# A change to a kernel

A Trainium2 kernel in Tile. Each change is traced through the code before it is run; then its result is given, and at the end why.

## The inputs

From the reference program:

~~~python
D_MODEL = 1024
BATCH = 1
SEQ = 1024
DEPTH = 1
HEAD_DIM = 64
BLOCK = 128
A_Q_HEADS = 16
A_KV_HEADS = 2
A_GROUP = A_Q_HEADS // A_KV_HEADS
A_WINDOW = 128
B_PATTERNS = ((128, 1), (512, 4), (2048, 16))
B_HEADS_PER_GROUP = 8
B_HEADS = B_HEADS_PER_GROUP * len(B_PATTERNS)
A_Q_W = A_Q_HEADS * HEAD_DIM
A_KV_W = A_KV_HEADS * HEAD_DIM
B_W = B_HEADS * HEAD_DIM
B_OUT_W = B_HEADS_PER_GROUP * HEAD_DIM
IN_W = A_Q_W + 2 * A_KV_W + 3 * B_W + 2 * D_MODEL
D_FF = -(-8 * D_MODEL // (3 * 256)) * 256
ROPE_THETA = 10000.0
LN_EPS = 1e-5
DEEPNORM_ALPHA = (2 * DEPTH) ** 0.25
DEEPNORM_BETA = (8 * DEPTH) ** -0.25
NEG_INF = -1e30
kernel_name = "hybrid_swa_sink_dilated_gated_deepnorm_adaln"
_drawn_inputs = setup_inputs
def setup_inputs(seed: int = 0) -> dict:
    key = jax.random.key(seed)
    ks = jax.random.split(key, 20)
    f32 = jnp.float32
    nrm = lambda k, shape, scale: jax.random.normal(k, shape, f32) * scale
    x = jax.random.normal(ks[0], (BATCH, SEQ, D_MODEL), f32)
    c = jax.random.normal(ks[1], (BATCH, D_MODEL), f32)
    offset = jax.random.randint(ks[2], (BATCH, 1), 0, 1024, dtype=jnp.int32)
    positions = offset + jnp.arange(SEQ, dtype=jnp.int32)[None, :]
    return {
        "x": x,
        "c": c,
        "positions": positions,
        "w_ada": nrm(ks[3], (DEPTH, D_MODEL, 6 * D_MODEL), 0.1 * D_MODEL ** -0.5),
        "b_ada": nrm(ks[4], (DEPTH, 6 * D_MODEL), 0.01),
        "w_in": nrm(ks[5], (DEPTH, D_MODEL, IN_W), D_MODEL ** -0.5),
        "sinks": nrm(ks[6], (DEPTH, A_Q_HEADS), 1.0),
        "w_branch_a": nrm(ks[7], (DEPTH, A_Q_W, D_MODEL), A_Q_W ** -0.5),
        "w_branch_b": nrm(ks[8], (DEPTH, B_OUT_W, D_MODEL), B_OUT_W ** -0.5),
        "w_o": nrm(ks[9], (DEPTH, D_MODEL, D_MODEL), DEEPNORM_BETA * D_MODEL ** -0.5),
        "ln1_g": 1.0 + nrm(ks[10], (DEPTH, D_MODEL), 0.02),
        "ln1_b": nrm(ks[11], (DEPTH, D_MODEL), 0.02),
        "w_gate_up": nrm(ks[12], (DEPTH, D_MODEL, 2 * D_FF), D_MODEL ** -0.5),
        "w_down": nrm(ks[13], (DEPTH, D_FF, D_MODEL), DEEPNORM_BETA * D_FF ** -0.5),
        "ln2_g": 1.0 + nrm(ks[14], (DEPTH, D_MODEL), 0.02),
        "ln2_b": nrm(ks[15], (DEPTH, D_MODEL), 0.02),
    }
def setup_inputs(seed=0):
    import zlib
    import numpy as np
    out = dict(_drawn_inputs(seed))
    spreads = {}
    factors = {'b_ada': 7.675,
     'sinks': 8.0,
     'ln1_g': 2.804,
     'ln1_b': 2.72,
     'ln2_g': 2.873,
     'ln2_b': 2.865}
    for name, (base, spread) in spreads.items():
        noise = np.random.default_rng([zlib.crc32(name.encode()), seed]).standard_normal(out[name].shape)
        drawn = base * np.exp(spread * noise) if base else spread * noise
        out[name] = __import__('jax').numpy.asarray(drawn.astype(out[name].dtype))
    for name, factor in factors.items():
        out[name] = (out[name] * factor).astype(out[name].dtype)
    return out
~~~

## The kernel

This version passes the check below. Parts that the changes do not touch are left out, as marked.

~~~python
import math
from contextlib import ExitStack
import numpy as np
import concourse.bass as bass
import concourse.tile as tile
from concourse import mybir
from concourse._compat import with_exitstack
F32 = mybir.dt.float32
F32R = mybir.dt.float32r
I32 = mybir.dt.int32
AF = mybir.ActivationFunctionType
OP = mybir.AluOpType
PSUM = bass.MemoryType.PSUM
DRAM = bass.MemoryType.DRAM
P = 128
T = 1024
D = 1024
KC = D // P
HD = 64
NB = T // P
TH = T // 2
A_PAIRS = 8
B_PAIRS = 4
B_DIL = (1, 4, 16)
D_FF = 2816
NF = D_FF // P
ALPHA = 2.0 ** 0.25
EPS = 1e-5
NEG = -1e30
QS = HD ** -0.5
TWO_PI = (6.28125, 0.0019350051879882812, 3.0199159819567866e-07)
PI_F = 3.1415925
ROUND = 12582912.0
SWAP16 = [(i + 16) % 32 for i in range(32)]
class Weights:
    def __init__(self, nc, pool, raw_bufs=3):
        self.nc, self.pool, self.ahead = nc, pool, raw_bufs
        self.jobs, self.raws, self.done, self.sent, self.used = [], {}, [], 0, 0
        self.limit = None
    def add(self, src, kh, scale=None, dest=None):
        self.jobs.append((src, kh, scale, dest))
    def send(self):
        while self.sent < min(len(self.jobs), len(self.done) + self.ahead):
            raw = self.pool.tile([P, 512], F32, name="w_raw", tag="w_raw", bufs=self.ahead)
            self.nc.sync.dma_start(raw, self.jobs[self.sent][0])
            self.raws[self.sent] = raw
            self.sent += 1
    def step(self):
        i = len(self.done)
        if i >= (len(self.jobs) if self.limit is None else self.limit):
            return
        self.send()
        _, kh, scale, dest = self.jobs[i]
        raw = self.raws.pop(i)
        if scale is not None:
            self.nc.gpsimd.tensor_tensor(raw, raw, scale(), op=OP.mult)
        if dest is None:
            hi, lo = [self.pool.tile([P, 512], F32R, name=s, tag=s, bufs=4) for s in ("w_hi", "w_lo")]
        else:
            hi, lo = dest()
        self.nc.scalar.activation(hi, raw, AF.Copy)
        self.nc.vector.tensor_tensor(lo, raw, hi, op=OP.subtract)
        self.done.append((hi, lo, kh))
        self.send()
    def prepare(self, pieces):
        while len(self.done) < min(self.used + pieces, len(self.jobs)):
            self.step()
    def take(self, pieces):
        self.prepare(pieces)
        got = self.done[self.used:self.used + pieces]
        self.used += pieces
        kh = got[0][2]
        n = 512 // kh
        return lambda k: [got[k // kh][s][:, (k % kh) * n:(k % kh + 1) * n] for s in range(2)]
@with_exitstack
def decoder_layer(ctx: ExitStack, tc: tile.TileContext, I, out, dbg=None):
    nc = tc.nc
    dbg = dbg or {}
    const = ctx.enter_context(tc.tile_pool(name="const", bufs=1))
    wpool = ctx.enter_context(tc.tile_pool(name="wpool", bufs=2))
    bigu = ctx.enter_context(tc.tile_pool(name="bigu", bufs=8))
    dram = ctx.enter_context(tc.tile_pool(name="dram", bufs=1, space=DRAM))
    ctx.enter_context(tc.manual_schedule())
    c_raw = const.tile([P, KC], F32, name="c_raw")
    nc.sync.dma_start(c_raw, I["c"])
    b_pp = const.tile([P, 48], F32, name="b_pp")
    ident = const.tile([P, P], F32, name="ident")
    ones = const.tile([P, P], F32, name="ones")
    nc.vector.memset(ones, 1.0)
    def split(hi, lo, src):
        nc.scalar.activation(hi, src, AF.Copy)
        nc.vector.tensor_tensor(lo, src, hi, op=OP.subtract)
    c_act = const.tile([P, KC], F32, name="c_act")
    nc.scalar.activation(c_act, c_raw, AF.Exp, scale=-1.0)
# ... lines 95 to 97 left out
    def wide(name, pool, halves=(0, 1)):
        ts = {(s, t, k): pool.tile([P, 4, TH], F32R, name=f"{name}{s}{t}{k}", tag="big")
              for t in halves for k in range(2) for s in range(2)}
        return lambda s, t, k: ts[s, t, k // 4][:, k % 4]
    u = wide("u", bigu)
    gates = {}
    def mac(ps, w, m, first, last):
        nc.tensor.matmul(ps, w[0], m[0], start=first, stop=False)
        nc.tensor.matmul(ps, w[0], m[1], start=False, stop=False)
        nc.tensor.matmul(ps, w[1], m[0], start=False, stop=last)
    ws = Weights(nc, wpool)
    EARLY = 3
    def add_chunk(src, pieces, kh, scale=None, dest=None):
        for i in range(pieces):
            ws.add(src[:, i * 512:(i + 1) * 512], kh, scale, dest)
# ... lines 113 to 134 left out
    late, wd_t, pools = {}, {}, {"bigu": bigu}
    def pair_dest(store, key, pool, name):
        def dest():
            if key not in store:
                store[key] = [pools[pool(key)].tile([P, 2, D], F32R, name=name, tag="big"), 0]
            hl, c = store[key]
            store[key][1] += 1
            return hl[:, 0, c * 512:(c + 1) * 512], hl[:, 1, c * 512:(c + 1) * 512]
        return dest
    for eh in range(2):
# ... lines 145 to 147 left out
    ws.limit = len(ws.jobs)
# ... lines 149 to 155 left out
    tab = ph1.enter_context(tc.tile_pool(name="tab", bufs=1, side="right"))
    ps_pj = ph1.enter_context(tc.tile_pool(name="ps_pj", bufs=2, space=PSUM))
    ps_s = ph1.enter_context(tc.tile_pool(name="ps_s", bufs=2, space=PSUM))
    ps_t = ph1.enter_context(tc.tile_pool(name="ps_t", bufs=2, space=PSUM))
    ps_o = ph1.enter_context(tc.tile_pool(name="ps_o", bufs=2, space=PSUM))
    cos_t = tab.tile([P, T], F32, name="cos_t")
    sin_t = tab.tile([P, T], F32, name="sin_t")
    mask = tab.tile([P, 3, P], F32, name="mask")
    mask_c = tab.tile([P, P], F32, name="mask_c")
    sinks = tab.tile([P, 16], F32, name="sinks")
    freq = tab.tile([P, 3], F32, name="freq")
    oa_d = dram.tile([A_PAIRS, P, T], F32, name="oa_d")
    ob_d = dram.tile([B_PAIRS, P, T], F32, name="ob_d")
    ga_d = dram.tile([KC, P, T], F32, name="ga_d")
    st_d = dram.tile([B_PAIRS, 3, 2, 2, T], F32, name="st_d")
    wt_d = dram.tile([B_PAIRS, 3, 2, T], F32, name="wt_d")
    wa_d = dram.tile([A_PAIRS, 2, T], F32, name="wa_d")
    h_d = dram.tile([NF, P, T], F32, name="h_d")
    early = {}
    with tc.tile_pool(name="pro", bufs=2) as pro:
        wa_t, xt_t, raw_t, early_w, acc_t = {}, {}, {}, {}, {}
        on_pe = (4, 0, 0, 1, 1, 1, 1, 1)
        def fetch(j):
            wa_t[j] = pro.tile([P, KC, 2 * P], F32, name="wa", bufs=3)
            for k in (0, 4):
                nc.sync.dma_start(wa_t[j][:, k:k + 4].rearrange("p a b -> p (a b)"),
                                  I["w_ada_m"][j][:, k * 2 * P:(k + 4) * 2 * P])
            xt_t[j] = pro.tile([P, T], F32, name="xt", bufs=3)
            nc.sync.dma_start(xt_t[j], I["xT"][j])
            if j < EARLY:
                raw_t[j] = pro.tile([P, T], F32, name="e_raw", bufs=2)
                nc.sync.dma_start(raw_t[j], I["w_in"][j])
        ps_m = ps_t.tile([P, TH], F32, name="pt")
        def ada_sum(j):
            acc_t[j] = pro.tile([P, 2 * P], F32, name="acc", bufs=2)
            k0 = on_pe[j]
            nc.vector.tensor_scalar(acc_t[j], wa_t[j][:, k0], c_act[:, k0:k0 + 1], None, op0=OP.mult)
            for k in range(k0 + 1, KC):
                nc.vector.scalar_tensor_tensor(acc_t[j], wa_t[j][:, k], c_act[:, k:k + 1], acc_t[j],
                                               op0=OP.mult, op1=OP.add)
        def ada_direct(j):
            for s in range(2):
                for k in range(on_pe[j]):
                    nc.tensor.matmul(ps_m[:, 2 * j + s:2 * j + s + 1], wa_t[j][:, k, s * P:(s + 1) * P],
                                     c_act[:, k:k + 1], start=(j == 0 and s == 0 and k == 0), stop=False,
                                     skip_group_check=True)
        def ada_rest(j):
            for s in range(2):
                nc.tensor.matmul(ps_m[:, 2 * j + s:2 * j + s + 1], acc_t[j][:, s * P:(s + 1) * P], ones[:, :1],
                                 start=False, stop=(s == 1), skip_group_check=True)
        def modulate(j):
            mod = pro.tile([P, 2], F32, name="mod", bufs=3)
            nc.vector.tensor_tensor(mod, ps_m[:, 2 * j:2 * j + 2], b_pp[:, j:j + 9:8], op=OP.add)
            nc.vector.tensor_scalar(mod[:, 1:2], mod[:, 1:2], 1.0, None, op0=OP.add)
            ut = pro.tile([P, T], F32, name="ut", bufs=2)
# ... lines 211 to 218 left out
        def first_macs(j):
            todo = [(e, k) for e in range(min(j + 1, EARLY)) for k in ([j] if j > e else range(j + 1))]
            def high(e, k):
                for t in range(2):
                    for i, w in enumerate(early_w[e][k]):
                        nc.tensor.matmul(early[e][t], w, u(0, t, k), start=(k == 0 and i == 0), stop=False,
                                         skip_group_check=True)
            def low(e, k):
                for t in range(2):
                    nc.tensor.matmul(early[e][t], early_w[e][k][0], u(1, t, k), start=False, stop=(k == KC - 1),
                                     skip_group_check=True)
# ... lines 230 to 233 left out
        def table_steps():
            ang = pro.tile([P, T], F32, name="ang", bufs=1)
            pb = [ps_s.tile([P, TH], F32, name="s") for _ in range(2)]
# ... lines 237 to 242 left out
            turn = pro.tile([P, T], F32, name="turn", bufs=1)
# ... lines 244 to 257 left out
        pos_i = pro.tile([1, T], I32, name="pos_i", bufs=1)
# ... lines 259 to 262 left out
        pos_f = pro.tile([1, T], F32, name="pos_f", bufs=1)
# ... lines 264 to 268 left out
        for j in range(KC):
# ... lines 270 to 288 left out
            if j < EARLY:
                hl = [pro.tile([P, T], F32R, name=s, bufs=EARLY) for s in ("e_hi", "e_lo")]
# ... lines 291 to 293 left out
                early[j] = [pool.tile([P, TH], F32, name=("pj", "s", "po")[j]) for _ in range(2)]
# ... lines 295 to 299 left out
        for _ in tables:
            pass
    att = ph1.enter_context(tc.tile_pool(name="att", bufs=2, side="right", reuse_waits="tile"))
    mask_a, mask_b = mask[:, 0:3:2], mask[:, 1:3]
    later = []
    def soon(n, fn):
        later.append([n, fn])
    def tick():
        for x in later:
            x[0] -= 1
        for x in [x for x in later if x[0] <= 0]:
            later.remove(x)
            x[1]()
    def flush():
        while later:
            tick()
    def gemm_u(ps, w, steps=(1, 5)):
        n = 0
        for t in range(2):
            for k in range(KC):
                mac(ps[t], w(k), (u(0, t, k), u(1, t, k)), k == 0, k == KC - 1)
                if k % 2:
                    if n in steps:
                        ws.step()
                    n += 1
                    yield t if k == KC - 1 else None
    def project(e, evacuate):
        if e in early:
            ps = early.pop(e)
            for t in range(2):
                evacuate(t, ps[t])
            return
        w = ws.take(2)
        ps = [ps_pj.tile([P, TH], F32, name="pj") for _ in range(2)]
        for t in gemm_u(ps, w):
            if t is not None:
                evacuate(t, ps[t])
            yield
    def by_residue(ap, r):
        return ap.rearrange("p (j r) -> p r j", r=r)
    def residue_half(ap, r, t):
        jn = TH // r
        return ap.rearrange("p (r j) -> p r j", r=r)[:, :, t * jn:(t + 1) * jn]
    def rotary(e, r, then):
        res = att.tile([P, T], F32, name="o", bufs=4) if e == 2 else att.tile([P, T], F32, name="r", bufs=1)
        def evacuate(t, ps):
            a = att.tile([P, TH], F32, name="ra", bufs=2)
            b = att.tile([P, TH], F32, name="rb", bufs=2)
            s = slice(t * TH, (t + 1) * TH)
            nc.vector.tensor_tensor(a, ps, cos_t[:, s], op=OP.mult)
            nc.vector.stream_shuffle(b, ps, SWAP16)
            eng = nc.vector if t and e < EARLY else nc.gpsimd
            eng.tensor_tensor(b, b, sin_t[:, s], op=OP.mult)
            eng.tensor_tensor(residue_half(res, r, t), by_residue(a, r), by_residue(b, r), op=OP.add)
            if t:
                then(res)
        return project(e, evacuate)
    LO, HI = slice(0, 64), slice(64, 128)
    def q_stacks(e, r, box):
        def stack(res, h):
            own, other = ((LO, HI), (HI, LO))[h]
            q = att.tile([P, T], F32R, name="qs", bufs=4)
            nc.scalar.activation(q[own], res[own], AF.Copy)
            nc.vector.tensor_tensor(q[other], res[own], q[own], op=OP.subtract)
            box.setdefault("q", []).append(q)
        def then(res):
            for h in range(2):
                soon(2 + h + (4 if e < EARLY else 0), lambda h=h: stack(res, h))
        return rotary(e, r, then)
    def k_stacks(e, r, both, box):
        def stack(res, h):
            own, other = ((LO, HI), (HI, LO))[h]
            kh = att.tile([P, T], F32R, name="kh", bufs=4)
# ... lines 373 to 376 left out
            if both or not los:
                los.append(att.tile([P, T], F32R, name="kl", bufs=2))
# ... lines 379 to 383 left out
        def then(res):
            for h in range(2):
                soon(2 + h + (2 if e < EARLY else 0), lambda h=h: stack(res, h))
        return rotary(e, r, then)
    def values(e, r, box):
        vt = att.tile([P, T], F32, name="vt", bufs=1)
        box["v"] = v = att.tile([P, NB, P], F32, name="v", bufs=2)
        def turn(h):
            pt = ps_t.tile([P, 4, P], F32, name="pt")
            for i in range(4):
                nc.tensor.transpose(pt[:, i, :], vt[:, (4 * h + i) * P:(4 * h + i + 1) * P], ident)
            nc.vector.tensor_copy(v[:, 4 * h:4 * h + 4, :], pt)
        def evacuate(t, ps):
            nc.scalar.activation(residue_half(vt, r, t), by_residue(ps, r), AF.Copy)
            if t:
                soon(2, lambda: turn(0))
                soon(3, lambda: turn(1))
        return project(e, evacuate)
    def scores(un, qr):
        box, prev, st = un["box"], un["prev"], un["st"]
        probs = att.tile([P, 2, 2, 2, P], F32, name="probs", bufs=2)
        un["probs", qr] = probs
        khs, kls = (box["kh"], box["kl"]) if "kv" not in un else ([kv_a["kh"][un["kv"]]] * 2, [kv_a["kl"][un["kv"]]] * 2)
        pss = [ps_s.tile([P, 2, 2, P], F32, name="s") for _ in range(2)]
# ... lines 408 to 418 left out
        mx = att.tile([P, 2, 2], F32, name="mx", bufs=3)
# ... lines 420 to 429 left out
    def exponentials(un, qr):
        prev, st, probs = un["prev"], un["st"], un["probs", qr]
        for h in range(2):
            for i in range(2):
                b = 2 * qr + i
                pr = probs[:, h, i, 0 if prev(b) else 1:]
                nc.scalar.activation(pr, pr, AF.Exp, bias=st[:, 0, h, b:b + 1], accum_out=st[:, 1, h, b:b + 1])
    def slots_of(un, b0, b1):
        slots = []
        for b in range(b0, b1):
            if un["prev"](b):
                slots.append((b, b - 1))
            slots.append((b, b))
        return slots
    def turn_probs(un, qr):
        probs, half = un.pop(("probs", qr)), qr // 2
        if qr % 2 == 0:
            un["pts", half] = att.tile([P, 2, 8, P], F32, name="ptsb", bufs=2)
# ... lines 448 to 450 left out
        for h in range(2):
            if not (h and together):
                pt = ps_t.tile([P, 4, P], F32, name="pt")
# ... lines 454 to 460 left out
    def weigh(un, half):
        slots = slots_of(un, 4 * half, 4 * half + 4)
        jobs, i = [], 0
# ... lines 464 to 468 left out
        po = ps_o.tile([P, TH], F32, name="po")
        pts = un.pop(("pts", half))
        if half == 0:
            un["o"] = att.tile([P, T], F32, name="o", bufs=4)
# ... lines 473 to 479 left out
    def tok(ap, r):
        return ap.rearrange("p (r j) -> p j r", r=r)
    def nat(ap, r):
        return ap.rearrange("p (j r) -> p j r", r=r)
    def send_stats(un):
        p, g = un["b"]
        pt = ps_t.tile([P, 4, P], F32, name="pt")
        nc.tensor.transpose(pt[:32, 0, :], un["st"].rearrange("p a h b -> p (a h b)"), ident)
        sr = att.tile([32, P], F32, name="sr", bufs=2)
        nc.vector.tensor_copy(sr, pt[:32, 0, :])
        nc.sync.dma_start(st_d[p, g].rearrange("a h (b q) -> (a h b) q", q=P), sr)
    outs, sums = {}, {}
    def keep_sums(un):
        p, st = un["a"], un["st"]
        es = att.tile([P, 2, NB], F32, name="es", bufs=2)
        for h in range(2):
            nc.scalar.activation(es[:, h], st[:, 0, h], AF.Exp, bias=un["sink"](h))
        nc.vector.tensor_tensor(es, es, st[:, 1], op=OP.add)
        nc.vector.reciprocal(es, es)
        sums["es", p] = es
    def send_sums(p):
        es = sums.pop(("es", p))
        pt = ps_t.tile([P, 4, P], F32, name="pt")
        nc.tensor.transpose(pt[:16, 0, :], es.rearrange("p h b -> p (h b)"), ident)
        sr = att.tile([32, P], F32, name="sr", bufs=2)
        nc.vector.tensor_copy(sr[:16], pt[:16, 0, :])
        side(p)[0].dma_start(wa_d[p].rearrange("h (b q) -> (h b) q", q=P), sr[:16])
    def fetch_bcast(key, src):
        wb = att.tile([P, T], F32, name="wb", bufs=1) if key != A_PAIRS - 1 else att.tile([P, T], F32, name="vt", bufs=1)
        for h in range(2):
            side(key)[0].dma_start(wb[h * 64:(h + 1) * 64], src[h:h + 1].to_broadcast([64, T]))
        sums[key] = wb
    def side(p):
        return (nc.gpsimd, nc.gpsimd) if p == A_PAIRS - 1 else (nc.sync, nc.vector)
    def scale_a(p):
        o = outs.pop(p)
        side(p)[1].tensor_tensor(o, o, sums.pop(p), op=OP.mult)
        side(p)[0].dma_start(oa_d[p], o)
        if "oa" in dbg:
            nc.sync.dma_start(dbg["oa"][p], o)
    def combine_load(p):
        buf = att.tile([P, T], F32, name="cst", bufs=1)
        sums[p] = buf
        st = buf[:16, :6 * P].rearrange("p (g s q) -> p g s q", g=3, s=2)
        for g, r in enumerate(B_DIL):
            for s in range(2):
                for h in range(2):
                    src = st_d[p, g, s, h].rearrange("(r b j) -> b r j", r=r, b=NB)
                    nc.sync.dma_start(st[h * 8:(h + 1) * 8, g, s].rearrange("p (r j) -> p r j", r=r), src)
# ... lines 529 to 546 left out
    def combine_apply(p, g):
        og, o0, r = outs[p, g], outs[p, 0], B_DIL[g]
        nc.vector.tensor_tensor(og, og, sums.pop((p, g)), op=OP.mult)
        if g:
            nc.vector.tensor_tensor(nat(o0, r), nat(o0, r), tok(og, r), op=OP.add)
        if g == 2:
            nc.sync.dma_start(ob_d[p], o0)
            if "ob" in dbg:
                nc.sync.dma_start(dbg["ob"][p], o0)
# ... lines 556 to 565 left out
    def sigmoid_half(dst, ps):
        nc.scalar.activation(dst, ps, AF.Tanh, scale=0.5)
        nc.vector.tensor_scalar(dst, dst, 0.5, 0.5, op0=OP.mult, op1=OP.add)
    def stream():
# ... lines 570 to 581 left out
        for dc in tail_gates:
            g = att.tile([P, T], F32, name="r", bufs=1)
# ... lines 584 to 589 left out
    def pump(upto):
        while progress[0] < min(upto, total):
            next(flow)
            progress[0] += 1
            tick()
    def unit(n):
        return units[n] if 0 <= n < len(units) else {}
# ... lines 597 to 617 left out
    LEAD = 6
    subs = [(un, qr) for un in units for qr in range(4)]
    pump(ends[0] + LEAD + 2)
    for s in range(len(subs) + 2):
# ... lines 622 to 624 left out
        at = lambda x: pump(min(int(start + (stop - start) * (i + x) / 4), total - 1))
        if s < len(subs):
            un, qr = subs[s]
            if qr == 0:
                un["st"] = att.tile([P, 2, 2, NB], F32, name="st", bufs=3)
# ... lines 630 to 647 left out
    for _ in flow:
# ... lines 649 to 657 left out
    zp = ctx.enter_context(tc.tile_pool(name="zp", bufs=2, side="right", reuse_waits="tile"))
    misc = ctx.enter_context(tc.tile_pool(name="misc", bufs=1, side="right", reuse_waits="tile"))
    pools["low"] = low = ctx.enter_context(tc.tile_pool(name="low", bufs=6, reuse_waits="tile"))
    ph2b = ExitStack()
    mix = ph2b.enter_context(tc.tile_pool(name="mix", bufs=2, reuse_waits="tile"))
    ps2x = ExitStack()
    ps_2 = ps2x.enter_context(tc.tile_pool(name="ps_2", bufs=8, space=PSUM, reuse_waits="tile"))
    merged = [zp.tile([P, 4, T], F32, name="zt", tag="zt") for _ in range(2)]
    def mrg(dc, t):
        return merged[dc // 4][:, dc % 4, t * TH:(t + 1) * TH]
    o_src = [oa_d[p] for p in range(A_PAIRS)] + [ob_d[p] for p in range(B_PAIRS)]
    o_raws, o_sent = [], [0]
    def send_parts(upto):
        while o_sent[0] < min(upto, len(o_src)) and len(o_raws) < 2:
            raw = mix.tile([P, T], F32, name="o_raw", bufs=2)
            nc.sync.dma_start(raw, o_src[o_sent[0]])
            o_raws.append(raw)
            o_sent[0] += 1
    def o_parts(b):
        parts = []
        for k in range(4):
            send_parts(4 * b + 4)
            hl = low.tile([P, 2, T], F32R, name="o_hl", tag="big")
            split(hl[:, 0], hl[:, 1], o_raws.pop(0))
            parts.append(hl)
        return parts
    shsc = misc.tile([P, 2, KC], F32, name="shsc")
    def ada_steps():
        for m in (2, 3, 4, 5):
            acc = mix.tile([P, T], F32, name="acc", bufs=1)
            raws = {}
            for k in range(KC + 1):
                if k < KC:
                    raws[k] = mix.tile([P, T], F32, name="a_raw", bufs=2)
# ... lines 692 to 698 left out
            if m in (2, 5):
                gt = (mix if m == 2 else misc).tile([P, T], F32, name=f"gate{m}", bufs=1)
                nc.sync.dma_start(gt, I["b_ada"][:, m * D:(m + 1) * D].to_broadcast([P, D]))
                for t in range(2):
                    s = slice(t * TH, (t + 1) * TH)
                    ps = ps_2.tile([P, TH], F32, name="p2")
# ... lines 705 to 708 left out
            else:
                ps = ps_2.tile([P, TH], F32, name="p2")
# ... lines 711 to 717 left out
    def make_gate(i, *steps):
        g = mix.tile([P, T], F32, name="gt", bufs=2)
        gts[i] = g
        if i in made_early:
            nc.sync.dma_start(g, ga_d[i - 8])
            return
        ps = [ps_2.tile([P, TH], F32, name="p2") for _ in range(2)]
        for n, t in enumerate(gemm_u(ps, ws.take(2), *steps)):
            if n % 4 == 2:
                next(ada, None)
            if t is not None:
                sigmoid_half(g[:, t * TH:(t + 1) * TH], ps[t])
    def merge(b, dc, t, ps, g):
        m = mrg(dc, t)
        if b == 0:
            nc.scalar.activation(m, ps, AF.Copy)
        elif b == 1:
            nc.vector.tensor_tensor(m, m, ps, op=OP.add)
            nc.gpsimd.tensor_tensor(m, m, g[:, t * TH:(t + 1) * TH], op=OP.mult)
        else:
            tmp = mix.tile([P, TH], F32, name="gy", tag="half", bufs=4)
            nc.vector.tensor_tensor(tmp, ps, g[:, t * TH:(t + 1) * TH], op=OP.mult)
            nc.gpsimd.tensor_tensor(m, m, tmp, op=OP.add)
    mg = None
    send_parts(2)
    def split_merged(dcs):
        for dc in dcs:
            for t in range(2):
                split(mg(0, t, dc), mg(1, t, dc), mrg(dc, t))
                if "mg" in dbg:
                    nc.sync.dma_start(dbg["mg"][dc * P:(dc + 1) * P, t * TH:(t + 1) * TH], mrg(dc, t))
    for kind, i in order:
# ... lines 750 to 762 left out
        ps = [ps_2.tile([P, TH], F32, name="p2") for _ in range(2)]
        for n, (t, k) in enumerate([(t, k) for t in range(2) for k in range(4)] if dc not in (0, KC - 1) else
# ... lines 765 to 767 left out
            if n == 3:
                ws.step()
        if dc == 3:
            send_parts(len(o_src))
        for t in range(2):
            merge(b, dc, t, ps[t], gts.get(i))
# ... lines 774 to 777 left out
    for _ in ada:
        pass
    def norm_params(n):
        gb = misc.tile([P, 2, D], F32, name="gb", tag="gb")
        for i, s in enumerate("gb"):
            nc.sync.dma_start(gb[:, i], I[f"ln{n}_{s}"].to_broadcast([P, D]))
        return gb
    bst = {}
    def half_stats(tb, eh):
        if eh == 0:
            bst[tb] = misc.tile([P, 2, 6], F32, name="bst", bufs=3)
        nc.vector.bn_stats(bst[tb][:, eh], zrow(tb)[:, eh * 512:(eh + 1) * 512])
    def moments(tb):
        mv = misc.tile([P, 2], F32, name="bmv", bufs=3)
        nc.vector.bn_aggr(mv, bst.pop(tb))
        rs = misc.tile([P, 2], F32, name="brs", bufs=3)
        nc.vector.tensor_scalar(rs[:, 0:1], mv[:, 1:2], EPS, None, op0=OP.add)
        nc.scalar.activation(rs[:, 0:1], rs[:, 0:1], AF.Sqrt)
        return mv, rs
    def norm_quick(tb, gb, dst=None):
        z = zrow(tb)
        mv, rs = moments(tb)
        nc.vector.scalar_tensor_tensor(z, z, mv[:, 0:1], gb[:, 0], op0=OP.subtract, op1=OP.mult)
        nc.vector.reciprocal(rs[:, 0:1], rs[:, 0:1])
        for c in ((slice(0, D),) if dst is None else (slice(0, 512), slice(512, D))):
            nc.vector.scalar_tensor_tensor(z[:, c], z[:, c], rs[:, 0:1], gb[:, 1, c], op0=OP.mult, op1=OP.add)
            if dst is not None:
                nc.sync.dma_start(dst[tb * P:(tb + 1) * P, c], z[:, c])
    def norm_shared(tb, gb, dst):
        z = zrow(tb)
        mv, rs = moments(tb)
        nc.vector.reciprocal(rs[:, 0:1], rs[:, 0:1])
        nc.vector.scalar_tensor_tensor(rs[:, 1:2], mv[:, 0:1], -1.0, rs[:, 0:1], op0=OP.mult, op1=OP.mult)
        nc.scalar.activation(z, z, AF.Identity, bias=rs[:, 1:2], scale=rs[:, 0:1])
        def finish():
            nc.vector.tensor_tensor(z, z, gb[:, 0], op=OP.mult)
            nc.gpsimd.tensor_tensor(z, z, gb[:, 1], op=OP.add)
            nc.sync.dma_start(dst[tb * P:(tb + 1) * P], z)
        return finish
    gb1 = norm_params(1)
    zt = [zp.tile([P, 4, T], F32, name="zt", tag="zt") for _ in range(2)]
    def zrow(tb):
        return zt[tb // 4][:, tb % 4, :]
    def m_blk(k, tb):
        c = slice((tb % 4) * P, (tb % 4 + 1) * P)
        return mg(0, tb // 4, k)[:, c], mg(1, tb // 4, k)[:, c]
    xr_t, XB = {}, (4, 2)
    def fetch_x(tb, eh, pool):
        xr_t[tb, eh] = pool.tile([P, 512], F32, name="xr", tag="half" if eh == 0 else "xr", bufs=XB[eh])
        nc.sync.dma_start(xr_t[tb, eh], I["x"][tb * P:(tb + 1) * P, eh * 512:(eh + 1) * 512])
    def residual(ps, tb, eh):
        nc.vector.scalar_tensor_tensor(zrow(tb)[:, eh * 512:(eh + 1) * 512], xr_t.pop((tb, eh)), ALPHA, ps,
                                       op0=OP.mult, op1=OP.add)
    banks = [ps_2.tile([P, TH], F32, name="p2") for _ in range(NB)]
    for tb in range(XB[0]):
        fetch_x(tb, 0, mix)
    for kp in range(4):
        w = ws.take(2)
        for k2 in range(2):
            k = 2 * kp + k2
            for tb in range(NB):
                mac(banks[tb], m_blk(k, tb), w(k2), k == 0, k == KC - 1)
                if tb == 1 or (tb == 5 and k >= 2):
                    ws.step()
    for tb in range(NB):
        residual(banks[tb], tb, 0)
        if tb + XB[0] < NB:
            fetch_x(tb + XB[0], 0, mix)
    w_late = [ws.take(2) for _ in range(4)]
    ps2x.close()
    ph2b.close()
    gx = ctx.enter_context(tc.tile_pool(name="gx", bufs=2, side="right", reuse_waits="tile"))
    x2_ctx = ExitStack()
    x2p = x2_ctx.enter_context(tc.tile_pool(name="x2p", bufs=1, side="right", reuse_waits="tile"))
    ps_f = ctx.enter_context(tc.tile_pool(name="ps_f", bufs=6, space=PSUM, reuse_waits="tile"))
    ps_x = ctx.enter_context(tc.tile_pool(name="ps_x", bufs=2, space=PSUM, reuse_waits="tile"))
    lnpp = misc.tile([P, 2, KC], F32, name="lnpp")
# ... lines 855 to 857 left out
    def normalize(tb):
        z = zrow(tb)
        mv, rs = moments(tb)
        nc.vector.reciprocal(rs[:, 0:1], rs[:, 0:1])
        nc.vector.scalar_tensor_tensor(rs[:, 1:2], mv[:, 0:1], -1.0, rs[:, 0:1], op0=OP.mult, op1=OP.mult)
        nc.scalar.activation(z, z, AF.Identity, bias=rs[:, 1:2], scale=rs[:, 0:1])
    def gain(tb):
        nc.gpsimd.tensor_tensor(zrow(tb), zrow(tb), gb1[:, 0], op=OP.mult)
        nc.gpsimd.tensor_tensor(zrow(tb), zrow(tb), gb1[:, 1], op=OP.add)
    def turned(dst, t, dc):
        px = ps_x.tile([P, 4, P], F32, name="px")
        for i in range(4):
            nc.tensor.transpose(px[:, i, :], zt[t][:, i, dc * P:(dc + 1) * P], ident)
        nc.scalar.activation(dst, px.rearrange("p a b -> p (a b)"), AF.Identity,
                             bias=lnpp[:, 1, dc:dc + 1], scale=lnpp[:, 0, dc:dc + 1])
    B = {}
    def operand(name, pool):
        B[name] = [pool.tile([P, 4, TH], F32R, name=f"{name}{s}", tag="big") for s in ("h", "l")]
    def split_to(name, k, src, eng=None):
        hi, lo = B[name]
        nc.scalar.activation(hi[:, k], src, AF.Copy)
        (eng or nc.vector).tensor_tensor(lo[:, k], src, hi[:, k], op=OP.subtract)
    raw11 = low.tile([P, 4, TH], F32, name="raw11", tag="big")
    raw21 = x2p.tile([P, 4, TH], F32, name="raw21")
    def early_input(dc):
        name, raw, k = ("b11", raw11, dc) if dc < 4 else ("b21", raw21, dc - 4)
        if name not in B:
            operand(name, bigu)
        turned(raw[:, k], 0, dc)
        split_to(name, k, raw[:, k], nc.gpsimd)
    raws, sums_w, ready = {}, {}, []
    def g_load(p, both=True):
        r1 = gx.tile([P, T], F32, name="r1", bufs=2)
        nc.sync.dma_start(r1, I["w_gate_up"][p])
        r2 = None
        if both:
            r2 = gx.tile([P, T], F32, name="r2", bufs=2)
            nc.sync.dma_start(r2, I["w_gate_up"][NF + p])
        raws[p] = (r1, r2)
    H0, H1 = slice(0, 512), slice(512, 1024)
    def g_sums(p, step):
        r1, r2 = raws[p]
        tt = nc.gpsimd.tensor_tensor
        if step == 0:
            s1 = gx.tile([P, 512], F32, name="s1", bufs=1)
            s2 = gx.tile([P, 512], F32, name="s2", bufs=1)
            sums_w[p] = (s1, s2)
            tt(s1, r2[:, H0], r2[:, H1], op=OP.add)
        elif step == 1:
            tt(sums_w[p][1], sums_w[p][0], r1[:, H0], op=OP.subtract)
        elif step == 2:
            tt(r2[:, H0], r1[:, H0], r2[:, H0], op=OP.subtract)
        else:
            tt(r1[:, H1], r1[:, H1], sums_w[p][1], op=OP.subtract)
    PRODUCTS = ("b11", "b21", "t2", "t1", "t3", "b22", "t4")
    def g_source(p, i):
        r1, r2 = raws[p]
        return (lambda: r1[:, H0], lambda: r1[:, H1], lambda: sums_w[p][1], lambda: sums_w[p][0],
                lambda: r2[:, H0], lambda: r1[:, H1], lambda: r2[:, H1])[i]()
    def g_split(p, i):
        hi, lo = [wpool.tile([P, 512], F32R, name=s, tag=s, bufs=4) for s in ("w_hi", "w_lo")]
        split(hi, lo, g_source(p, i))
        ready.append((hi, lo))
    def product(ps, i, first):
        hi, lo = ready.pop(0)
        b = B[PRODUCTS[i]]
        for k in range(4):
            c = slice(k * P, (k + 1) * P)
            for n, (w, m) in enumerate(((hi, b[0]), (hi, b[1]), (lo, b[0]))):
                nc.tensor.matmul(ps, w[:, c], m[:, k], start=first and k == 0 and n == 0, stop=k == 3 and n == 2,
                                 skip_group_check=True)
    EARLY_PAIRS = 3
    INPUT_AT = {5: (2, 4, 6), 6: (1, 3, 5), 7: (2, 5)}
    input_dc = iter(range(KC))
    fetch_x(0, 1, x2p)
    fetch_x(1, 1, x2p)
    for tb in range(NB):
        half_stats(tb, 0)
        ps = ps_f.tile([P, TH], F32, name="pf")
# ... lines 937 to 940 left out
        residual(ps, tb, 1)
        if tb + 2 < NB:
            fetch_x(tb + 2, 1, x2p)
        half_stats(tb, 1)
        normalize(tb)
        if tb == 3:
            g_load(0, False)
            g_load(1, False)
        if tb in (4, 5):
            g_split(tb - 4, 0)
            g_split(tb - 4, 1)
    g_load(2, False)
    acc = {}
    for p in range(EARLY_PAIRS):
        acc[p] = [ps_f.tile([P, TH], F32, name="pf") for _ in range(2)]
    operand("t2", bigu)
    operand("t1", bigu)
    operand("t3", low)
    operand("b22", low)
    def late_input(k):
        r12, r22, t1, t2 = [x2p.tile([P, TH], F32, name=n) for n in ("r12", "r22", "rt1", "rt2")]
        turned(r12, 1, k)
        turned(r22, 1, k + 4)
        nc.vector.tensor_tensor(t1, r12, raw11[:, k], op=OP.subtract)
        nc.vector.tensor_tensor(t2, r22, t1, op=OP.subtract)
        split_to("t2", k, t2)
        split_to("t1", k, t1)
        nc.gpsimd.tensor_tensor(r12, r22, r12, op=OP.subtract)
        nc.gpsimd.tensor_tensor(raw21[:, k], raw21[:, k], t2, op=OP.subtract)
        split_to("b22", k, r22)
        split_to("t3", k, r12)
    late_input(0)
    for p in range(EARLY_PAIRS):
        for i in range(2):
            product(acc[p][i], i, True)
            if p == 0:
                g_split(2, i)
            if (p, i) in ((0, 1), (1, 0), (1, 1)):
                late_input({(0, 1): 1, (1, 0): 2, (1, 1): 3}[p, i])
            if (p, i) == (1, 0):
                g_load(0)
                g_load(1)
    operand("t4", low)
    for k in range(4):
        split_to("t4", k, raw21[:, k])
    x2_ctx.close()
    ev = ctx.enter_context(tc.tile_pool(name="ev", bufs=1, side="right", reuse_waits="tile"))
    jobs = [(p, i) for p in range(NF) for i in range(2 if p < EARLY_PAIRS else 0, 7)]
    prepared = [0]
    for step in range(3):
        g_sums(0, step)
    def g_prepare(upto):
        while prepared[0] < min(upto, len(jobs)):
            p, i = jobs[prepared[0]]
            if i == 5:
                g_sums(p, 3)
            g_split(p, i)
            prepared[0] += 1
    ws.limit = None
    groups = [3] * 6 + [4]
    hs, h_raw = {}, {}
    def h_load(f):
        h_raw[f] = gx.tile([P, T], F32, name="h_raw", tag="r1" if f % 2 else "r2", bufs=2)
        nc.sync.dma_start(h_raw[f], h_d[f])
    def h_prepare(f):
        hs[f] = pools[down_pool(f)].tile([P, 2, T], F32R, name="h", tag="big")
        split(hs[f][:, 0], hs[f][:, 1], h_raw.pop(f))
    n = 0
    for p in range(NF):
        ps = dict(zip("ab", acc.pop(p))) if p in acc else {}
        s, g = {}, [None, None]
        kept = lambda name: ev.tile([P, TH], F32, name=name)
        for i in range(7):
            if (p, i) in jobs:
                g_prepare(n + 3)
            bank = "abacaca"[i]
            if bank not in ps:
                ps[bank] = ps_f.tile([P, TH], F32, name="pf")
            if (p, i) in jobs:
                product(ps[bank], i, i in (0, 1, 3))
                n += 1
            x = ps[bank]
            if i in (0, 2, 3, 4):
                s[i] = kept(f"c{i}")
                nc.scalar.activation(s[i], x, AF.Copy)
            if i in (1, 5):
                t = i // 5
                g[t] = ev.tile([P, TH], F32, name="g", bufs=4)
                nc.vector.tensor_tensor(g[t], s[0 if i == 1 else 2], x, op=OP.add)
                nc.scalar.activation(g[t], g[t], AF.Silu)
            if i == 4:
                nc.gpsimd.tensor_tensor(s[4], s[4], s[3], op=OP.add)
            if i == 6:
                nc.vector.tensor_tensor(g[0], g[0], x, op=OP.mult)
# ... lines 1035 to 1037 left out
            if p + 1 < NF:
                if i == 2 and p + 1 not in (1,):
                    g_load(p + 1)
                if i in (3, 4, 5):
                    g_sums(p + 1, i - 3)
            else:
                if i == 1:
                    h_load(0)
                    h_load(1)
                if i in (2, 3, 4):
                    h_prepare(i - 2)
                    if i < 4:
                        h_load(i)
                    ws.step()
                    ws.step()
            if i == 6 and p < NB:
                gain(p)
    gb2 = norm_params(2)
    f0, ends, nxt = 0, [], 3
    for gi, n in enumerate(groups):
        fs = range(f0, f0 + n)
        f0 += n
        last = gi == len(groups) - 1
        todo = [] if last else list(range(f0, f0 + groups[gi + 1]))
        for f in todo[:2]:
            if f not in h_raw:
                h_load(f)
        for tb in range(NB):
            c = slice(tb * P, (tb + 1) * P)
            if todo and tb % 2 == 0 or len(todo) > 3 - tb // 2 and todo:
                f = todo.pop(0)
                h_prepare(f)
                ws.step()
                ws.step()
                if len(todo) > 1:
                    h_load(todo[1])
            for eh in range(2):
                es = slice(eh * 512, (eh + 1) * 512)
                pd = ps_f.tile([P, TH], F32, name="pf")
                for i, f in enumerate(fs):
                    wd, h = wd_t[f][0], hs[f]
                    mac(pd, (h[:, 0, c], h[:, 1, c]), (wd[:, 0, es], wd[:, 1, es]), i == 0, i == n - 1)
                z = zrow(tb)[:, es]
                nc.vector.scalar_tensor_tensor(z, z, ALPHA if gi == 0 else 1.0, pd, op0=OP.mult, op1=OP.add)
                if last:
                    half_stats(tb, eh)
                    if eh == 0 and tb:
                        ends.pop(0)()
            if last:
                if tb == NB - 1:
                    norm_quick(tb, gb2, out)
                else:
                    ends.append(norm_shared(tb, gb2, out))
def _chunks(w, kc):
    n = w.shape[1] // P
    return np.ascontiguousarray(w.reshape(kc, P, n, P).transpose(2, 1, 0, 3).reshape(n, P, kc * P))
def _layout(a):
    x = a["x"][0]
    w_in = a["w_in"][0]
    half = np.arange(HD // 2)
    perm = np.concatenate([half[:16], half[:16] + 32, half[16:], half[16:] + 32])
    def rot(w):
        return w.reshape(D, -1, HD)[:, :, perm].reshape(D, -1)
# ... lines 1101 to 1142 left out
def kernel(**inputs):
# ... lines 1144 to 1148 left out
    for name, a in arrays.items():
        a = np.ascontiguousarray(a)
        feed[f"in_{name}"] = a
        aps[name] = nc.dram_tensor(f"in_{name}", a.shape, mybir.dt.from_np(a.dtype), kind="ExternalInput").ap()
    out = nc.dram_tensor("out", (T, D), F32, kind="ExternalOutput").ap()
# ... lines 1154 to 1158 left out
~~~

## The check

Each version is built for the chip and then run in the instruction-level simulator with its race detector on. The run must end, and the outputs must be finite and agree with the reference within bounds. A version can fail by a data race, a semaphore race, a deadlock, NaN or inf, wrong values, a read of memory that it has not written, or a refusal by the build. The simulator fills memory that was never written with NaN and refuses most reads of bytes that still belong to an earlier tile. Tile gives a tile its slot at its first write; tiles of one tag take their slots in the order in which the code first writes them, while other ready work may be reordered; a deadlock over slots is found when the kernel is built.

## Change 1, to the kernel above

~~~diff
--- before.py
+++ after.py
@@ -821,9 +821,9 @@
     def m_blk(k, tb):
         c = slice((tb % 4) * P, (tb % 4 + 1) * P)
         return mg(0, tb // 4, k)[:, c], mg(1, tb // 4, k)[:, c]
-    xr_t, XB = {}, (4, 2)
+    xr_t, XB = {}, (4, 6)
     def fetch_x(tb, eh, pool):
-        xr_t[tb, eh] = pool.tile([P, 512], F32, name="xr", tag="half" if eh == 0 else "xr", bufs=XB[eh])
+        xr_t[tb, eh] = pool.tile([P, 512], F32, name="xr", tag="half" if eh == 0 else "r", bufs=XB[eh])
         nc.sync.dma_start(xr_t[tb, eh], I["x"][tb * P:(tb + 1) * P, eh * 512:(eh + 1) * 512])
     def residual(ps, tb, eh):
         nc.vector.scalar_tensor_tensor(zrow(tb)[:, eh * 512:(eh + 1) * 512], xr_t.pop((tb, eh)), ALPHA, ps,
@@ -949,46 +949,56 @@
         if tb in (4, 5):
             g_split(tb - 4, 0)
             g_split(tb - 4, 1)
-    g_load(2, False)
+        if tb == 5:
+            g_load(2, False)
+            g_load(0)
+        if tb == 6:
+            for step in range(3):
+                g_sums(0, step)
     acc = {}
     for p in range(EARLY_PAIRS):
         acc[p] = [ps_f.tile([P, TH], F32, name="pf") for _ in range(2)]
-    operand("t2", bigu)
-    operand("t1", bigu)
-    operand("t3", low)
-    operand("b22", low)
+    for name, pool in (("t2", bigu), ("t1", bigu), ("t3", low), ("b22", low)):
+        operand(name, pool)
+    raw_t2 = low.tile([P, 4, TH], F32, name="raw_t2", tag="big")
+    late = {}
     def late_input(k):
-        r12, r22, t1, t2 = [x2p.tile([P, TH], F32, name=n) for n in ("r12", "r22", "rt1", "rt2")]
+        r12, r22 = [wpool.tile([P, TH], F32, name="w_raw", tag="w_raw", bufs=3) if k == 3 else
+                    x2p.tile([P, TH], F32, name="r", tag="r", bufs=6) for _ in range(2)]
         turned(r12, 1, k)
         turned(r22, 1, k + 4)
-        nc.vector.tensor_tensor(t1, r12, raw11[:, k], op=OP.subtract)
-        nc.vector.tensor_tensor(t2, r22, t1, op=OP.subtract)
-        split_to("t2", k, t2)
-        split_to("t1", k, t1)
-        nc.gpsimd.tensor_tensor(r12, r22, r12, op=OP.subtract)
-        nc.gpsimd.tensor_tensor(raw21[:, k], raw21[:, k], t2, op=OP.subtract)
-        split_to("b22", k, r22)
-        split_to("t3", k, r12)
-    late_input(0)
-    for p in range(EARLY_PAIRS):
-        for i in range(2):
-            product(acc[p][i], i, True)
-            if p == 0:
-                g_split(2, i)
-            if (p, i) in ((0, 1), (1, 0), (1, 1)):
-                late_input({(0, 1): 1, (1, 0): 2, (1, 1): 3}[p, i])
-            if (p, i) == (1, 0):
-                g_load(0)
-                g_load(1)
-    operand("t4", low)
-    for k in range(4):
-        split_to("t4", k, raw21[:, k])
-    x2_ctx.close()
-    ev = ctx.enter_context(tc.tile_pool(name="ev", bufs=1, side="right", reuse_waits="tile"))
+        late[k] = r12, r22
+        nc.vector.tensor_tensor(raw11[:, k], r12, raw11[:, k], op=OP.subtract)
+        nc.vector.tensor_tensor(raw_t2[:, k], r22, raw11[:, k], op=OP.subtract)
+        split_to("t2", k, raw_t2[:, k])
+    def late_rest(name, k):
+        r12, r22 = late[k]
+        if name == "t1":
+            split_to("t1", k, raw11[:, k])
+            nc.gpsimd.tensor_tensor(r12, r22, r12, op=OP.subtract)
+        elif name == "t3":
+            split_to("t3", k, r12)
+            nc.gpsimd.tensor_tensor(raw21[:, k], raw21[:, k], raw_t2[:, k], op=OP.subtract)
+        elif name == "b22":
+            split_to("b22", k, r22)
+        else:
+            split_to("t4", k, raw21[:, k])
+    product(acc[0][0], 0, True)
+    g_split(2, 0)
+    product(acc[0][1], 1, True)
+    g_split(2, 1)
+    g_load(1)
+    for k, (p, i) in enumerate(((1, 0), (1, 1), (2, 0), (2, 1))):
+        late_input(k)
+        if k:
+            late_rest("t1", k - 1)
+        product(acc[p][i], i, True)
+        if k == 1:
+            g_split(0, 2)
+    late_rest("t1", 3)
+    g_split(0, 3)
     jobs = [(p, i) for p in range(NF) for i in range(2 if p < EARLY_PAIRS else 0, 7)]
-    prepared = [0]
-    for step in range(3):
-        g_sums(0, step)
+    prepared = [2]
     def g_prepare(upto):
         while prepared[0] < min(upto, len(jobs)):
             p, i = jobs[prepared[0]]
@@ -1008,10 +1018,20 @@
     n = 0
     for p in range(NF):
         ps = dict(zip("ab", acc.pop(p))) if p in acc else {}
+        if p == 1:
+            x2_ctx.close()
+            ev = ctx.enter_context(tc.tile_pool(name="ev", bufs=1, side="right", reuse_waits="tile"))
         s, g = {}, [None, None]
-        kept = lambda name: ev.tile([P, TH], F32, name=name)
+        def kept(name):
+            if p:
+                return ev.tile([P, TH], F32, name=name, bufs=4 if name == "g" else 1)
+            if not g[0]:
+                return wpool.tile([P, TH], F32, name="w_raw", tag="w_raw", bufs=3)
+            return x2p.tile([P, TH], F32, name="r", tag="r", bufs=6)
         for i in range(7):
-            if (p, i) in jobs:
+            if p == 0 and i == 2:
+                late_rest("t3", 0)
+            elif (p, i) in jobs:
                 g_prepare(n + 3)
             bank = "abacaca"[i]
             if bank not in ps:
@@ -1020,13 +1040,20 @@
                 product(ps[bank], i, i in (0, 1, 3))
                 n += 1
             x = ps[bank]
-            if i in (0, 2, 3, 4):
+            if i in (0, 2):
+                g[i // 2] = kept("g")
+                nc.scalar.activation(g[i // 2], x, AF.Copy)
+            if p == 0 and i == 2:
+                for k in range(1, 4):
+                    late_rest("t3", k)
+                operand("t4", low)
+                g_prepare(n + 2)
+            if i in (3, 4):
                 s[i] = kept(f"c{i}")
                 nc.scalar.activation(s[i], x, AF.Copy)
             if i in (1, 5):
                 t = i // 5
-                g[t] = ev.tile([P, TH], F32, name="g", bufs=4)
-                nc.vector.tensor_tensor(g[t], s[0 if i == 1 else 2], x, op=OP.add)
+                nc.vector.tensor_tensor(g[t], g[t], x, op=OP.add)
                 nc.scalar.activation(g[t], g[t], AF.Silu)
             if i == 4:
                 nc.gpsimd.tensor_tensor(s[4], s[4], s[3], op=OP.add)
@@ -1035,11 +1062,14 @@
                 nc.vector.tensor_tensor(g[1], g[1], s[4], op=OP.mult)
                 for t in range(2):
                     nc.sync.dma_start(h_d[p][:, t * TH:(t + 1) * TH], g[t])
+            if p == 0 and i in (3, 4):
+                for k in range(4):
+                    late_rest({3: "b22", 4: "t4"}[i], k)
             if p + 1 < NF:
-                if i == 2 and p + 1 not in (1,):
+                if i == (2 if p >= EARLY_PAIRS - 1 else 0) and p:
                     g_load(p + 1)
-                if i in (3, 4, 5):
-                    g_sums(p + 1, i - 3)
+                if i in ((3, 4, 5) if p >= EARLY_PAIRS else (2, 3, 4)):
+                    g_sums(p + 1, i - (3 if p >= EARLY_PAIRS else 2))
             else:
                 if i == 1:
                     h_load(0)
@@ -1050,8 +1080,8 @@
                         h_load(i)
                     ws.step()
                     ws.step()
-            if i == 6 and p < NB:
-                gain(p)
+            if i == 6 and EARLY_PAIRS <= p < EARLY_PAIRS + NB:
+                gain(p - EARLY_PAIRS)
     gb2 = norm_params(2)
     f0, ends, nxt = 0, [], 3
     for gi, n in enumerate(groups):
~~~

### Trace

1. The hunks in order.
 - `XB` goes from `(4, 2)` to `(4, 6)`. The `eh == 1` `xr` tiles move from tag `xr` to tag `r` in `x2p`.
 - `g_load(2, False)` and `g_load(0)` move to `tb == 5`, and `g_sums(0, 0..2)` to `tb == 6`.
 - `raw_t2` is added in `low`, tag `big`. `late` is rebound to a new dict.
 - late_input Its `r12, r22` come from `x2p` tag `r`, or from `wpool` tag `w_raw` when `k == 3`. `late_rest` does the other splits.
 - The `late_input` calls are reordered against the first products, `g_split(0, 2)` and `g_split(0, 3)` are issued early, and `prepared = [2]`.
 - `x2_ctx.close()` and pool `ev` move to `p == 1`. `kept` uses `w_raw` or `r` at `p == 0`.
 - `g[0]`, `g[1]` replace `c0`, `c2`. `t3`, `b22`, `t4` are filled at `p == 0`, `i` = 2, 3, 4.
 - `g_load`, `g_sums` and `gain` shift in `i` or `p`.

2. Tag `r` in `x2p`, six slots. Eight `xr` tiles come first, each read by `residual(ps, tb, 1)`. Six `r12`/`r22` tiles follow for k = 0, 1, 2. Then `p == 0` asks for `g[1]`, `c3` and `c4`. Is a slot free at `g[1]`? `late_rest("t3", 0)` runs before product i = 2, and its `split_to("t3", 0, r12)` is the last read of `r12(0)`, so one slot is free. `late_rest("t3", 1..3)` follows and frees `r12(1)` and `r12(2)` for `c3` and `c4`. Size: 6 × 2 KiB plus `raw21` 8 KiB makes 20 KiB. Before it was two `xr`, four named tiles and `raw21`, also 20 KiB.

3. Tag `big` in `low`, six slots. First writes run `raw11`, `raw_t2`, `t3` ×2, `b22` ×2, `t4` ×2. The seventh and eighth need `raw11` and `raw_t2` released. The last read of `raw11` is `split_to("t1", 3, raw11[:, 3])`, and of `raw_t2` the gpsimd subtract in `late_rest("t3", 3)`. Both are issued before `t4` is first written at i = 4. No cycle here.

4. Operand order against products. `PRODUCTS[2]` is `t2`, complete after `late_input(3)`. `t1` is complete after `late_rest("t1", 3)`. `t3` is complete at the end of i = 2, before product 4. `b22` is written at i = 3, before product 5, and `t4` at i = 4, before product 6. In the arithmetic, `raw11[:, k]` becomes r12 − r11, the old `t1`; `raw_t2` is r22 − t1, the old `t2`; `raw21 - raw_t2` is the old `t4` source. The values agree.

5. Weight pieces. `ready` holds (0,0), (0,1), (1,0), (1,1); then (2,0), (2,1), (0,2), (0,3) are appended, each after an earlier pop, so four `w_hi` slots suffice. With `prepared = [2]`, `jobs[2]` is (0, 4), prepared by `g_prepare(n + 2)` at n = 1. Product order and `ready` order match. In `r1` (two slots), `g_load(2, False)` needs loads 0's reads, `g_split(0, 0..1)` at tb = 4, and `g_load(0)` needs load 1's, `g_split(1, 0..1)` earlier in tb = 5. `s1(1)` at p = 0, i = 2 follows `g_split(0, 3)`. `s2(1)` at i = 3 follows `g_sums(0, 3)`, run by that trip's `g_prepare(4)`. These close.

6. PSUM. Six `acc` tiles fill `ps_f`. Bank `c` at p = 0, i = 3 needs a slot, and bank `b` was last read by the add at i = 1. Closed.

7. Tag `w_raw` in `wpool`, `bufs=3`. The new tiles are `r12(3)`, `r22(3)` and `g[0]` of p = 0, exactly three. Who else holds these slots? `Weights.send` writes them: `while self.sent < min(len(self.jobs), len(self.done) + self.ahead)`, with `ahead` 3. That loop does not look at `limit`. `step` ends with `self.done.append((hi, lo, kh))` and `self.send()`, so after every step `sent` is `done + 3` as long as jobs remain. Three raws are then sent and unread, in all three slots.

8. Do jobs remain beyond `limit`? Steps after `ws.limit = None` in the printed code: at `p = NF - 1`, i = 2, 3, 4, two each, makes 6. In the down loop, two for each f of the later groups: 3 × 5 + 4 = 19 values, 38 steps. The total is 44 = 2 × `NF`, the two 512-wide pieces of each of the 22 `wd_t` entries, which only `dest()` inside `step` fills. So 44 jobs follow the limit. The `add` calls for them are not printed (lines 149 to 155 directly after `ws.limit = len(ws.jobs)` are left out). A limit below the end of the list has an effect only if jobs past it are already in the list while `ws.step()` runs in the w_o loop, which fits their being added there.

9. Trace with L = limit. Eight `w_o` takes of two pieces end at `w_late = [ws.take(2) for _ in range(4)]`. On the last permitted step `done` becomes L, and `send` issues `dma_start` for jobs L, L+1, L+2. Those three down-projection raws hold all `w_raw` slots. A further `ws.step()` returns at `i >= ... self.limit`. If any permitted step were still outstanding, the three slots would equally hold unread raws.

10. The readers of raws L.. include `activation(hi, raw, AF.Copy)` and the subtract in `step`, first called at `p = NF - 1`, after `late_input(3)` in the code. Under `tc.manual_schedule()` can they be moved ahead? They come after `late_input(3)` on the scalar queue, and the Trainium skill gives ScalarE and VectorE as strict FIFO.

11. `late_input(3)` first writes `r12` through `turned`, a scalar `activation`. That needs a `w_raw` slot, released only after a scalar activation and a vector subtract behind it. `product(acc[2][1], 1, True)` comes after that call, but the split of `t2` for k = 3 and then product (0, 2) need `r12(3)`, and p = 0 to 21 must go through ScalarE before the release. The wait closes on itself. `g[0]` at p = 0 would ask for the third slot in the same way.

12. Remaining places. `ev` opens at p = 1 after `x2_ctx.close()`, with `gx` below it on the right side, so stack order holds. `gain` runs on tb 0..7 at p = 3..10, before the down loop reads `zrow`. The rebinding of `late` comes after `w_late` took its operands from `ws.done`. No further fault appears.

13. Weighing: the `w_raw` borrowing is the only fault found. It is met at `late_input(3)` on every schedule, since the slot's release lies behind the waiter on the same queue. The unseen part is where the 44 jobs are added; the printed limit and step count point to before the w_o loop. The forecast is a slot deadlock found when the kernel is built.

Verdict before the run: it deadlocks (chance of passing: 12 in 100).

### Result

The version deadlocked.

~~~text
DeadlockException: Deadlock detected!
Tile w_raw_10633 (needed by I-10640, InstActivation from kernel.py::871) is waiting for a slot of tag 'w_raw' (without tag= or offset=, a tile's tag is its name) of pool 'wpool' (bufs=3); all of that tag's slots are held by w_raw_10010, w_raw_10027, w_raw_9992.
If the tiles on a line above must be live at the same time, raise bufs= for their tag or give some of them another tag.
  line 1184, in kernel: with tile.TileContext(nc) as tc:
~~~

## Trying a fix

Steps 7 to 11 found this fault. The tile w_raw_10633, needed by I-10640 at line 871, is `r12` of `late_input(3)`; w_raw_9992, w_raw_10010 and w_raw_10027 are the three prefetched raws. A repair must stop `send` at `limit`, so that the borrowed slots are free.

~~~diff
--- before.py
+++ after.py
@@ -41,5 +41,6 @@
         self.jobs.append((src, kh, scale, dest))
     def send(self):
-        while self.sent < min(len(self.jobs), len(self.done) + self.ahead):
+        end = len(self.jobs) if self.limit is None else self.limit
+        while self.sent < min(end, len(self.done) + self.ahead):
             raw = self.pool.tile([P, 512], F32, name="w_raw", tag="w_raw", bufs=self.ahead)
             self.nc.sync.dma_start(raw, self.jobs[self.sent][0])
~~~

With `send` bounded, the last permitted step leaves no unread raw, so `r12(3)`, `r22(3)` and `g[0]` of p = 0 fit the three `w_raw` slots. The 44 down pieces start only after `limit` is None, in the first step at `p = NF - 1`, when the borrowers are long released. `step` sends before it pops, so the key exists. The risk is a left-out line that relies on the prefetch, or a later fault in the reordered slots of `r` or `big`. Chance of passing: 85 in 100.

The patched version passed the check.

The run confirms that bounding `send` by `limit` cures the fault for the check; the patched version was not run on a chip. The try says that a repair "must stop `send` at `limit`"; that is one repair, not the only one. The message names two others, a larger `bufs=` for the tag or another tag for some of its tiles, and neither was tried. Every line of change 1 stays. Given up is the prefetch of the first three down-projection raws across the gate-up pairs: their loads now start in the first `ws.step()` at `p = NF - 1`, i = 2, just before the first is split. A `ws.send()` placed after the borrowers, with `limit` lifted, could restore part of that overlap.

## Why change 1 failed

The deciding rule comes from the code and the message: while all three slots are held, a new tile of tag `w_raw` waits until all readers of at least one holder are done. Here the readers of every holder came behind the waiter in the manual order, so no slot could be released.

In the original kernel the same prefetch past `limit` was harmless: `late_input` used `x2p`, and nothing else wanted `w_raw` before the down pieces were split.

On a chip. The build stops while the instructions are being ordered, so no program exists and nothing reaches a chip.

The trace in hindsight. Step 7 decided it, by noticing that `send` ignores `limit`; step 11 closed the cycle. Step 9 is false in "`send` issues `dma_start` for jobs L, L+1, L+2": with `sent` at `done + 3`, the last permitted step sends only L+2, and L and L+1 went out in the two steps before. The separated holder numbers fit that.

Recounted and holding: 6 + 38 = 44 steps, the six `r` slots, and three borrowed `w_raw` tiles.

Step 8 inferred, without seeing the left-out lines, that the late jobs were already listed; the three holders bear that out. Step 10 leaned on the ScalarE queue as strict FIFO, whereas the build stops on a slot wait that closes with the manual order. Step 12's lack of a second fault is supported by the patched version passing with those lines unchanged.

To carry over. When a change borrows slots of a tag that a prefetcher also fills, check whether the prefetcher's send bound respects the same limit as its consumer. Either way, count the tiles that are sent and unread when the borrower asks for a slot, and find where in the issue order their readers come.
